# A change to a kernel

A Trainium2 kernel in Tile. Each change is traced through the code before it is run; then its result is given, and at the end why.

## The inputs

From the reference program:

~~~python
D_MODEL = 1024
BATCH = 1
SEQ = 256
DEPTH = 1
MEM_LEN = 256
CHUNK = 64
ML_HEADS = 4
ML_DV = D_MODEL // ML_HEADS
ML_DQK = ML_DV // 2
ML_QK_W = ML_HEADS * ML_DQK
ML_V_W = ML_HEADS * ML_DV
GDN_DK = 128
GDN_DV = 128
GDN_QK_HEADS = D_MODEL // GDN_DK
GDN_V_HEADS = 2 * GDN_QK_HEADS
GDN_QK_W = GDN_QK_HEADS * GDN_DK
GDN_V_W = GDN_V_HEADS * GDN_DV
GDN_CONV_CH = 2 * GDN_QK_W + GDN_V_W
CONV_K = 4
XA_HEADS = 4
XA_DH = D_MODEL // XA_HEADS
N_EXPERTS = 32
TOP_K = 4
D_EXPERT = D_MODEL
SWIGLU_LIMIT = 7.0
SWIGLU_ALPHA = 1.702
MOE_BLOCK = 256
DN_ALPHA = (2 * DEPTH) ** 0.25
DN_BETA = (8 * DEPTH) ** -0.25
LN_EPS = 1e-5
RMS_EPS = 1e-6
IN_SPLITS = (ML_QK_W, ML_QK_W, ML_V_W, ML_V_W, 2 * ML_HEADS,
             GDN_CONV_CH, GDN_V_W, GDN_V_HEADS, GDN_V_HEADS, D_MODEL, D_MODEL)
IN_W = sum(IN_SPLITS)
kernel_name = 'hybrid_mlstm_gdn_xattn_moe_deepnorm'
~~~

The reference program's inputs, by name, type and shape:

~~~text
x: float32 [1, 256, 1024]
mem: float32 [1, 256, 1024]
ln_in_g: float32 [1024]
ln_in_b: float32 [1024]
w_in: float32 [1, 1024, 11304]
ml_gate_bias: float32 [1, 8]
ml_norm_g: float32 [1, 1024]
gdn_conv_w: float32 [1, 4, 4096]
gdn_a_log: float32 [1, 16]
gdn_dt_bias: float32 [1, 16]
gdn_norm_g: float32 [1, 128]
w_branch_ml: float32 [1, 1024, 1024]
w_branch_gdn: float32 [1, 2048, 1024]
w_mix_out: float32 [1, 1024, 1024]
ln1_g: float32 [1, 1024]
ln1_b: float32 [1, 1024]
xa_wq: float32 [1, 1024, 1024]
xa_wk: float32 [1, 1024, 1024]
xa_wv: float32 [1, 1024, 1024]
xa_wo: float32 [1, 1024, 1024]
ln2_g: float32 [1, 1024]
ln2_b: float32 [1, 1024]
w_router: float32 [1, 1024, 32]
b_router: float32 [1, 32]
w_gu: float32 [1, 32, 1024, 2048]
b_gu: float32 [1, 32, 2048]
w_dn: float32 [1, 32, 1024, 1024]
b_dn: float32 [1, 32, 1024]
ln3_g: float32 [1, 1024]
ln3_b: float32 [1, 1024]
~~~

## The kernel

This version passes the check below. Parts that the changes do not touch are left out, as marked.

~~~python
from contextlib import ExitStack
import concourse.bass as bass
import concourse.tile as tile
from concourse import mybir
from concourse._compat import with_exitstack
F32 = mybir.dt.float32
F32R = mybir.dt.float32r
BF16 = mybir.dt.bfloat16
I32 = mybir.dt.int32
U32 = mybir.dt.uint32
AF = mybir.ActivationFunctionType
OP = mybir.AluOpType
AX = mybir.AxisListType
PSUM = bass.MemoryType.PSUM
DRAM = bass.MemoryType.DRAM
S = 256
D = 1024
KT = 8
CH = 64
NCH = S // CH
HQ = 8
HV = 16
MH = 4
NE = 32
CAP = 64
ALPHA = 2.0 ** 0.25
NEG = -1.0e30
RING = 20
ORD = "vmvvmvvmvvmvmmmm"
JY = 2
FILL = ["", "", "0", "gu", ""]
IY = 4
KD = (1, 1)
KQ = ((0, 1), (1, 1), (2, 1), (0, 0), (3, 1), (1, 0), (2, 0), (3, 0))
DS = 6
LN1Y = 2
GM_PRE = 3
R0 = 2
LY = 2
LY0 = 2
LY1 = 1
RY = [1, 0, 1, 2, 1, 1]
LK = 2
# ... lines 44 to 46 left out
    def __init__(self, w2d, r0, c0, x, tm=False, first=True, last=True, evac=None, before=None, after=None):
        self.w2d, self.r0, self.c0, self.x, self.tm = w2d, r0, c0, x, tm
        self.first, self.last, self.evac, self.before, self.after = first, last, evac, before, after
        self.ps, self.half_evac = None, None
@with_exitstack
def tile_layer(ctx: ExitStack, tc: tile.TileContext, A, out, stop=None):
# ... lines 53 to 57 left out
    const = ctx.enter_context(tc.tile_pool(name="const", bufs=1))
    keep = ctx.enter_context(tc.tile_pool(name="keep", bufs=1))
    dram = ctx.enter_context(tc.tile_pool(name="dram", bufs=1, space=DRAM))
    pctx = ctx.enter_context(ExitStack())
    psum = pctx.enter_context(tc.tile_pool(name="psum", bufs=1, space=PSUM))
    sm = ctx.enter_context(tc.tile_pool(name="small", bufs=2))
    rctx = ctx.enter_context(ExitStack())
    wpool = rctx.enter_context(tc.tile_pool(name="wpool", bufs=1, side="right"))
    act1 = rctx.enter_context(tc.tile_pool(name="act1", bufs=6, side="right"))
    tmp = rctx.enter_context(tc.tile_pool(name="tmp", bufs=9, side="right"))
    lctx = ctx.enter_context(ExitStack())
    act2 = lctx.enter_context(tc.tile_pool(name="act2", bufs=9))
    mk_pool = lctx.enter_context(tc.tile_pool(name="mix_small", bufs=1))
    def ps_proj(name):
        return psum.tile([128, 512], F32, name=name, tag="pp", bufs=3)
    def ps_misc(name):
        return psum.tile([128, 512], F32, name=name, tag="pt", bufs=5)
    def a1(shape, dt, name):
        return act1.tile(shape, dt, name=name, tag="a1")
    def a2(shape, dt, name):
        return act2.tile(shape, dt, name=name, tag="a2")
    def t2(shape, name, dt=F32):
        return tmp.tile(shape, dt, name=name, tag="t2")
    def bcast_row(dst, ap1d):
        nc.gpsimd.dma_start(dst, bass.AP(tensor=ap1d.tensor, offset=ap1d.offset, ap=[[0, 128], [1, D]]))
    def dump(t):
        nc.sync.dma_start(out[0].rearrange("(t p) d -> p t d", p=128), t)
    blocks = []
    sides = []
    def load(b, by_cols=False):
        b.raw = wpool.tile([128, KT, 256], F32, name="w_raw", tag="w_raw", bufs=2)
        b.hi, b.lo = [], []
        for c in range(2 if by_cols else 0):
            cs = slice(c * 128, (c + 1) * 128)
            nc.sync.dma_start(b.raw[:, :, cs],
                              b.w2d[b.r0:b.r0 + D, b.c0 + c * 128:b.c0 + (c + 1) * 128].rearrange("(k p) c -> p k c", p=128))
        for kh in range(0 if by_cols else 2):
            r0 = b.r0 + kh * 512
            nc.sync.dma_start(b.raw[:, 4 * kh:4 * kh + 4],
                              b.w2d[r0:r0 + 512, b.c0:b.c0 + 256].rearrange("(k p) c -> p k c", p=128))
    def split_part(b, c):
        if b.tm:
            shape, raw = [128, 4, 256], b.raw[:, 4 * c:4 * c + 4]
        else:
            shape, raw = [128, KT, 128], b.raw[:, :, c * 128:(c + 1) * 128]
        sp = wpool.tile([128, 2] + shape[1:], F32R, name="w_sp", tag="w_sp", bufs=4)
        hi, lo = sp[:, 0], sp[:, 1]
        nc.scalar.copy(hi, raw)
        nc.vector.tensor_sub(lo, raw, hi)
        b.hi.append(hi)
        b.lo.append(lo)
    def half(b, c, ks=None):
        xh, xl = b.x
        if b.ps is None:
            if b.last and not b.half_evac:
                b.ps = ps_proj("ps_proj").rearrange("p (c t) -> p c t", c=2)
            else:
# ... lines 115 to 117 left out
        for k in ks or range(KT):
            st, sp = b.first and k == 0, b.last and k == KT - 1
            if b.tm:
                wh, wl = b.hi[k // 4][:, k % 4], b.lo[k // 4][:, k % 4]
# ... lines 122 to 129 left out
    def step_sides():
        for g in list(sides):
            try:
                next(g)
            except StopIteration:
                sides.remove(g)
    def drain(g):
        if g in sides:
            for _ in g:
                pass
            sides.remove(g)
    def spawn(g):
        sides.append(g)
        try:
            next(g)
        except StopIteration:
            sides.remove(g)
        return g
    def run_blocks(seq, ahead=()):
        full = list(seq) + list(ahead)
        def get(i):
            return full[i] if i < len(full) else None
        prev = None
        for i, b in enumerate(seq):
            for c in range(2):
                if c == 0:
                    for j in (i, i + 1, i + 2):
                        nb = get(j)
                        if nb is not None and not hasattr(nb, "raw"):
                            load(nb)
                    while len(b.hi) < 2:
                        split_part(b, len(b.hi))
                nb = get(i + 1)
                while nb is not None and len(nb.hi) < (2 if nb.tm else c + 1):
                    split_part(nb, len(nb.hi))
                if c == 0 and b.before:
                    b.before()
                if not b.first and c == 0:
                    b.ps = full[i - 1].ps if i else prev_ps
                half(b, c)
                step_sides()
                if c == 0 and prev is not None and prev.last and prev.evac:
                    spawn(prev.evac(prev.ps))
                    prev = None
                if b.half_evac:
                    b.half_evac(b.ps[c], c)
            prev = b
        if prev is not None and prev.evac:
            spawn(prev.evac(prev.ps))
    def evac_now(gen):
        for _ in gen:
            pass
    ident = const.tile([128, 128], F32, name="ident")
    imj = const.tile([128, 128], F32, name="imj")
    nc.gpsimd.iota(imj, pattern=[[1, 128]], base=0, channel_multiplier=-1, allow_small_or_imprecise_dtypes=True)
    nc.vector.tensor_scalar(ident, imj, 0.0, None, op0=OP.is_equal)
    ones = const.tile([128, 128], F32, name="ones")
    nc.vector.memset(ones, 1.0)
    eps_ln = const.tile([128, 1], F32, name="eps_ln")
    nc.vector.memset(eps_ln, 1e-5)
    eps_rms = const.tile([128, 1], F32, name="eps_rms")
    nc.vector.memset(eps_rms, 1e-6)
    mt = a1([128, 2, D], F32, "mem_t")
    for c in range(2):
        for t in range(2):
            nc.sync.dma_start(mt[:, t, c * 512:(c + 1) * 512], mem2[t * 128:(t + 1) * 128, c * 512:(c + 1) * 512])
    hres = keep.tile([128, 2, D], F32, name="hres")
    def affine_col(dst, src, g, b, on_act):
        if on_act:
            nc.scalar.activation(dst, src, AF.Identity, bias=b, scale=g)
        else:
            nc.vector.tensor_scalar(dst, src, g, b, op0=OP.mult, op1=OP.add)
    def transpose_split(src, hi, lo, gb=None):
        for kp in range(KT // 2):
# ... lines 204 to 208 left out
            h = ps
            if gb is not None:
                h = t2([128, 2, S], "hT")
                for k in range(2):
# ... lines 213 to 217 left out
    def gen_affine(gb, g, b, n):
        bcast_row(gb[:, 0], g)
        bcast_row(gb[:, 1], b)
        for _ in range(n):
            yield
        for t in range(2):
            yield
            nc.vector.tensor_mul(hres[:, t], hres[:, t], gb[:, 0])
            yield
            nc.vector.tensor_add(hres[:, t], hres[:, t], gb[:, 1])
    def small_params():
        P = {}
# ... lines 230 to 232 left out
        rb = P["rb"] = mk_pool.tile([128, 2], F32, name="rb")
        nc.gpsimd.memset(rb, 0.0)
        def col(dst, ap, off, n, step):
            nc.gpsimd.dma_start(dst, bass.AP(tensor=ap.tensor, offset=ap.offset + off, ap=[[step, n], [1, 1]]))
# ... lines 237 to 241 left out
        P["smif"] = mk_pool.tile([128, KT, 8], F32, name="smif")
        P["sgab"] = mk_pool.tile([128, KT, 32], F32, name="sgab")
# ... lines 244 to 251 left out
    P = small_params()
# ... lines 253 to 256 left out
    mask128 = mk_pool.tile([128, 128], F32, name="mask128")
    nc.vector.tensor_scalar(mask128, imj, 0.0, NEG, op0=OP.is_lt, op1=OP.mult)
    mask_t = mk_pool.tile([128, CH], F32, name="mask_t")
    mask_n = mk_pool.tile([128, CH], F32, name="mask_n")
# ... lines 261 to 264 left out
    sel_m = mk_pool.tile([MH, MH, 128], F32, name="sel_m")
    nc.vector.tensor_copy(sel_m, ident[:MH, :MH][:, :, None].to_broadcast([MH, MH, 128]))
    sel_p = a2([16, HQ, 2, 64], F32, "sel_p")
    r16 = mk_pool.tile([16, 2, HQ], F32, name="r16")
    nc.vector.tensor_copy(r16, ident[:16, :16].rearrange("r (p h) -> r p h", p=2))
    nc.vector.tensor_copy(sel_p, r16.rearrange("r p h -> r h p")[:, :, :, None].to_broadcast([16, HQ, 2, 64]))
    rst = mk_pool.tile([96, 2, 3, HQ], F32, name="rst")
# ... lines 272 to 274 left out
    sgn = mk_pool.tile([128, 1], F32, name="sgn")
# ... lines 276 to 288 left out
    kT_d = dram.tile([128, KT * S], F32, name="kT_d")
    C = {}
    def gen_ln_in():
        st = sm.tile([128, 2, 2, 6], F32, name="ln_st0")
        mv = sm.tile([128, 2, 4], F32, name="ln_mv0")
        for _ in range(LY0):
            yield
        for t in range(2):
            for i in range(2):
                nc.vector.bn_stats(st[:, t, i], hres[:, t, i * 512:(i + 1) * 512])
            nc.vector.bn_aggr(mv[:, t, 0:2], st[:, t])
        nc.scalar.activation(mv[:, :, 2], mv[:, :, 1], AF.Sqrt, bias=eps_ln)
        nc.vector.reciprocal(mv[:, :, 3], mv[:, :, 2])
        for _ in range(LY1):
            yield
        for t in range(2):
            nc.vector.tensor_scalar(hres[:, t], hres[:, t], mv[:, t, 0:1], mv[:, t, 3:4], op0=OP.subtract, op1=OP.mult)
        pg = ps_misc("ps_gbin")
        nc.tensor.transpose(pg[:, :16], P["gb_r"], ident[:16, :16])
        gbc = mk_pool.tile([128, 16], F32, name="gbc_in")
        nc.vector.tensor_copy(gbc, pg[:, :16])
        for _ in range(LY):
            yield
        for i, _ in enumerate(transpose_split(hres, hT_hi, hT_lo, gbc)):
            if i % LK == LK - 1:
                yield
    def ev_xk(u):
        def f(ps):
            nc.scalar.copy(kT_sp[:, 2 * u:2 * u + 2], ps)
            if u == 3:
                nc.gpsimd.dma_start(kT_d, kT_sp.rearrange("p k t -> p (k t)"))
            return
            yield
        return f
    def gen_rows0():
        fac = C["fac"] = mk_pool.tile([128, 1], F32, name="fac")
# ... lines 325 to 331 left out
        cw = C["cw"] = mk_pool.tile([128, 4, 32], F32, name="cw")
        nc.vector.tensor_copy(cw, pv[:, 0:128].rearrange("p (j t) -> p j t", j=4))
        ng = C["ng"] = mk_pool.tile([128, 9], F32, name="ng")
# ... lines 335 to 337 left out
    def gen_rows():
# ... lines 339 to 344 left out
        stack = C["stack"] = mk_pool.tile([96, S], F32, name="stack")
        nc.vector.memset(stack, 0.0)
        L = slice(64, 112)
        R = a2([128, 8, S], F32, "row_tmp")
        rows, sp_u, sp_w, sp_l, cum, dmul = (R[:, i] for i in range(6))
        li = R[0:MH, 6]
        bcum = R[0:MH, 7]
        nc.vector.tensor_scalar(rows[L], ps[L, :S], rb[L, 0:1], sgn[L], op0=OP.add, op1=OP.mult)
        nc.vector.tensor_scalar(li, ps[0:4, :S], rb[0:4, 0:1], None, op0=OP.add)
        nc.scalar.activation(sp_w[L], rows[L], AF.Abs)
        nc.scalar.activation(sp_u[L], sp_w[L], AF.Exp, scale=-1.0)
        nc.vector.memset(dmul, 1.0)
        for c in range(NCH):
            nc.vector.memset(dmul[96:128, c * CH:c * CH + 1], 0.0)
        nc.vector.tensor_scalar(sp_w[L], sp_u[L], 1.0, None, op0=OP.add)
        for _ in range(RY[0]):
            yield
        nc.scalar.activation(sp_l[L], sp_w[L], AF.Ln)
        nc.vector.scalar_tensor_tensor(sp_u[L], sp_w[L], 1.0, sp_u[L], op0=OP.subtract, op1=OP.subtract)
        nc.vector.reciprocal(sp_w[L], sp_w[L])
        for _ in range(RY[1]):
# ... lines 366 to 372 left out
        for _ in range(RY[2]):
# ... lines 374 to 378 left out
        for _ in range(RY[3]):
# ... lines 380 to 386 left out
        gcol = C["gcol"] = mk_pool.tile([128, NCH, 3, HQ], F32, name="gcol")
        nc.vector.tensor_copy(gcol, pg)
        edec = C["edec"] = mk_pool.tile([128, NCH, HQ], F32, name="edec")
        nc.vector.tensor_sub(edec, gcol[:, :, 2], gcol[:, :, 0])
        nc.scalar.activation(edec, edec, AF.Exp)
        egam = C["egam"] = mk_pool.tile([128, NCH, HQ], F32, name="egam")
        nc.scalar.activation(egam, gcol[:, :, 0], AF.Exp)
        for _ in range(RY[4]):
# ... lines 395 to 398 left out
        mc = C["mc"] = mk_pool.tile([MH, S], F32, name="mc")
# ... lines 400 to 402 left out
        for _ in range(RY[5]):
# ... lines 404 to 413 left out
        egt = C["egt"] = mk_pool.tile([128, NCH, HV], F32, name="egt")
        nc.scalar.activation(egt, pe1, AF.Exp)
        mflo = C["mflo"] = mk_pool.tile([128, 2, MH], F32, name="mflo")
        nc.scalar.activation(mflo, pc[:, :, 1], AF.Exp, scale=-1.0)
        mcol = C["mcol"] = mk_pool.tile([128, 2, MH], F32, name="mcol")
# ... lines 419 to 443 left out
    ss = mk_pool.tile([128, NCH, 16], F32, name="ss")
    sel16 = mk_pool.tile([128, 31], F32, name="sel16")
    nc.gpsimd.memset(sel16, 0.0)
    nc.gpsimd.memset(sel16[:, 15:16], 1.0)
    b2 = mk_pool.tile([128, NCH, HQ], F32, name="b2")
    begam = mk_pool.tile([128, NCH, HQ], F32, name="begam")
    rbeta = mk_pool.tile([128, NCH, HQ], F32, name="rbeta")
    def conv_taps(ps, ch0):
        cw = C["cw"]
        y = t2([128, 2, S], "cv_y")
        for c in range(2):
            nc.scalar.activation(y[:, c], ps[:, c], AF.Copy, scale=cw[:, 3, ch0 + c:ch0 + c + 1])
        for j in range(1, 4):
            for c in range(2):
                nc.vector.scalar_tensor_tensor(y[:, c, j:], ps[:, c, :S - j], cw[:, 3 - j, ch0 + c:ch0 + c + 1],
                                               y[:, c, j:], op0=OP.mult, op1=OP.add)
        return y
# ... lines 461 to 508 left out
    def gen_kk():
        e_t, e_n, gcol = C["e_t"], C["e_n"], C["gcol"]
        yield
        t = sm.tile([128, NCH, HQ], F32, name="b2_t")
# ... lines 513 to 530 left out
    def gen_inv():
        a_n = C["e_n"]
        an2 = a_n.rearrange("p h c j -> p (h c) j")
        a_d = dram.tile([4, 32, 32, 32], F32, name="a_d")
# ... lines 535 to 544 left out
        for _ in range(4):
# ... lines 546 to 557 left out
        xt_d = dram.tile([4, 32, 32, 32], F32, name="xt_d")
        x_d = dram.tile([2, 32, 32, 32], F32, name="x_d")
# ... lines 560 to 570 left out
        for _ in range(IY):
# ... lines 572 to 610 left out
    oss = mk_pool.tile([128, NCH, HQ], F32, name="oss")
    def gen_scan():
# ... lines 613 to 616 left out
        for c in range(NCH):
            V = {}
            def key_state(g):
                gs = slice(4 * g, 4 * g + 4)
                p = ps_misc("ps_ks").rearrange("p (h d) -> p h d", h=4)
                for k in range(4):
                    for par in range(2):
                        nc.tensor.matmul(p[par * 64:par * 64 + 64, k], kq[g][:, k, c, 0], st[:, 4 * g + k, par],
                                         start=True, stop=True)
                t1 = t2([128, 4, 128], "sc_t")
                nc.vector.tensor_mul(t1, p, begam[:, c, gs][:, :, None].to_broadcast([128, 4, 128]))
                nc.vector.tensor_sub(vP[g][:, :, c], vP[g][:, :, c], t1)
# ... lines 629 to 688 left out
        t = sm.tile([128, NCH, HQ], F32, name="os_t")
# ... lines 690 to 704 left out
    M = {}
    def ev_mqk(u):
        def f(ps):
            if "qk" not in M:
                M["qk"] = a1([128, 2, MH, S], F32, "mqk")
            nc.scalar.activation(M["qk"][:, u // 2, 2 * (u % 2):2 * (u % 2) + 2], ps, AF.Copy,
                                 scale=1.0 if u < 2 else 128.0 ** -0.5)
            return
            yield
        return f
    def ev_mv(u):
        def f(ps):
            if "v" not in M:
                M["v"] = a1([128, 2, MH, 256], F32, "mvt")
            nc.scalar.copy(M["v"][:, :, u], ps)
            return
            yield
        return f
    def gen_mlstm():
        mqk, mvt, mc, mcol, mflo = M["qk"], M["v"], C["mc"], C["mcol"], C["mflo"]
        hm = M["h"] = a1([128, 2, D], F32, "hm")
        v4 = mk_pool.tile([128, 3, MH, 2], F32, name="ml_v")
        E = {}
# ... lines 728 to 774 left out
    def ev_gm(u):
        def f(ps):
            if "gm" not in M:
                M["gm"] = a1([128, KT, S], F32, "gm")
            nc.scalar.activation(M["gm"][:, 2 * u:2 * u + 2], ps, AF.Sigmoid)
            return
            yield
        return f
# ... lines 783 to 804 left out
    def ev_yml(u):
        def f(ps):
            m = M["gm"][:, 2 * u:2 * u + 2]
            nc.vector.tensor_mul(m, m, ps)
            return
            yield
        return f
    og = []
    def ev_gz(u):
        def f(ps):
            drain(C["scan"])
            if len(og) <= u // 4:
                og.append((a2([128, KT, S], F32R, f"og_hi{u // 4}"), a2([128, KT, S], F32R, f"og_lo{u // 4}")))
            sg = t2([128, 2, S], "gate_s")
            nc.scalar.activation(sg, ps, AF.Silu)
            hi, lo = og[u // 4]
            ks = slice(2 * (u % 4), 2 * (u % 4) + 2)
            nc.vector.tensor_mul(sg, sg, C["oT"][u // 4][:, ks])
            yield
            nc.scalar.copy(hi[:, ks], sg)
            nc.vector.tensor_sub(lo[:, ks], sg, hi[:, ks])
        return f
    mT = []
    def ev_gg(u):
        def f(ps):
            if "gg" not in M:
                M["gg"] = a1([128, 4, 2, S], F32, "gg")
            nc.scalar.activation(M["gg"][:, u], ps, AF.Sigmoid)
            return
            yield
        return f
    def ev_yg(u):
        def f(ps):
            if not mT:
                mT.extend([a1([128, KT, S], F32R, "mT_hi"), a1([128, KT, S], F32R, "mT_lo")])
            sg = M["gg"][:, u]
            ks = slice(2 * u, 2 * u + 2)
            for c in range(2):
                nc.vector.tensor_mul(sg[:, c], sg[:, c], ps[c])
            nc.vector.tensor_add(sg, sg, M["gm"][:, ks])
            nc.scalar.copy(mT[0][:, ks], sg)
            nc.vector.tensor_sub(mT[1][:, ks], sg, mT[0][:, ks])
            return
            yield
        return f
    LN = {}
    def ev_res(which, u):
        def f(ps, t=slice(0, 2)):
            if which not in LN:
                LN[which] = (sm.tile([128, 2, 4, 6], F32, name=f"ln_st{which}"), sm.tile([128, 2, 4], F32, name=f"ln_mv{which}"))
            cs = slice(u * 256, (u + 1) * 256)
            nc.vector.scalar_tensor_tensor(hres[:, t, cs], hres[:, t, cs], ALPHA, ps, op0=OP.mult, op1=OP.add)
            for i in (range(2) if isinstance(t, slice) else [t]):
                nc.vector.bn_stats(LN[which][0][:, i, u], hres[:, i, cs])
            return
            yield
        return f
    def ev_norm(which):
        def f(ps, t):
            for _ in ev_res(which, 3)(ps, t):
                pass
            st, mv = LN[which]
            nc.vector.bn_aggr(mv[:, t, 0:2], st[:, t])
            nc.scalar.activation(mv[:, t, 2:3], mv[:, t, 1:2], AF.Sqrt, bias=eps_ln)
            nc.vector.reciprocal(mv[:, t, 3:4], mv[:, t, 2:3])
            nc.vector.tensor_scalar(hres[:, t], hres[:, t], mv[:, t, 0:1], mv[:, t, 3:4], op0=OP.subtract, op1=OP.mult)
        return f
# ... lines 872 to 897 left out
    for i, _ in enumerate(transpose_split(mt, memT_hi, memT_lo)):
# ... lines 899 to 906 left out
    def start_kk():
        def g():
            yield from gen_kk()
            yield from gen_inv()
            while C.get("v_done", 0) < HQ:
                yield
            yield from gen_scan()
        C["scan"] = spawn(g())
    conv[10].before = start_kk
    def start_decay():
        spawn(gen_decay())
# ... lines 918 to 943 left out
    XA = {}
    def gen_mem2():
        mt2 = a1([128, 2, D], F32, "mem_t2")
        nc.gpsimd.dma_start(mt2, mem2.rearrange("(t p) d -> p t d", p=128))
        XA["m_hi"] = a1([128, KT, S], F32R, "memT2_hi")
        XA["m_lo"] = a1([128, KT, S], F32R, "memT2_lo")
        for _ in range(3):
            yield
        yield from transpose_split(mt2, XA["m_hi"], XA["m_lo"])
# ... lines 953 to 963 left out
    late = ctx.enter_context(tc.tile_pool(name="late", bufs=1, reuse_waits="tile"))
    ring1 = ctx.enter_context(tc.tile_pool(name="ring1", bufs=6, reuse_waits="tile"))
    xctx = ctx.enter_context(ExitStack())
    xa2 = xctx.enter_context(tc.tile_pool(name="xa2", bufs=3, reuse_waits="tile"))
    def ax(shape, dt, name):
        return xa2.tile(shape, dt, name=name, tag="ax")
    W = {"n": 0, "pool2": None, "t": {}}
    def load_expert_tile():
        n = W["n"]
        if n >= NE * 12:
            return
        W["n"] += 1
        e, i = divmod(n, 12)
        r = n if n < RING - 1 else (list(range(8)) + [RING - 1] + list(range(8, RING - 1)))[(n - RING + 1) % RING]
        if r < 6:
            w = ring1.tile([128, 2 * D], F32, name="ew1", tag="ew1")
        elif r < 12:
            w = a1([128, 2 * D], F32, "ew2")
        elif r < 14:
            w = wpool.tile([128, 2 * D], F32, name="ew3", tag="w_raw", bufs=2)
        elif r < 18:
            w = wpool.tile([128, 2 * D], F32, name="ew4", tag="w_sp", bufs=4)
        else:
            w = W["pool2"].tile([128, 2 * D], F32, name="ew5", tag="ew5")
        if i < 8:
            nc.sync.dma_start(w, A["w_gu"][0, e, i * 128:(i + 1) * 128, :])
        else:
            k = i - 8
            for q in range(2) if n == NE * 12 - 1 else [slice(0, 2)]:
                nc.sync.dma_start(w.rearrange("p (k c) -> p k c", k=2)[:, q],
                                  A["w_dn"][0, e, k * 256:(k + 1) * 256, :].rearrange("(k p) c -> p k c", p=128)[:, q])
        W["t"][e, i] = w
    gbr = late.tile([32, 128], F32, name="gbr")
    for i, nm in enumerate(("ln1_g", "ln1_b", "ln2_g", "ln2_b")):
        nc.gpsimd.dma_start(gbr[8 * i:8 * i + 8], A[nm].rearrange("o (k p) -> (o k) p", p=128))
    gbc = late.tile([128, 32], F32, name="gbc")
    wr = late.tile([128, KT, NE], F32, name="wr")
    nc.gpsimd.dma_start(wr, A["w_router"][0].rearrange("(k p) e -> p k e", p=128))
    br = late.tile([1, NE], F32, name="br")
    nc.gpsimd.dma_start(br, A["b_router"])
    bgu = late.tile([128, 512], F32, name="bgu")
    for g in range(4):
        nc.gpsimd.dma_start(bgu[g * 32:(g + 1) * 32], A["b_gu"][0, :, g * 512:(g + 1) * 512])
    bdn = late.tile([128, 512], F32, name="bdn")
# ... lines 1008 to 1010 left out
    io32 = late.tile([128, NE], F32, name="io32")
    nc.gpsimd.iota(io32, pattern=[[1, NE]], base=0, channel_multiplier=0, allow_small_or_imprecise_dtypes=True)
    io64 = late.tile([128, CAP], F32, name="io64")
    nc.gpsimd.iota(io64, pattern=[[1, CAP]], base=1, channel_multiplier=0, allow_small_or_imprecise_dtypes=True)
    tri = late.tile([128, 128], BF16, name="tri")
    nc.vector.tensor_scalar(tri, imj, 0.0, None, op0=OP.is_gt)
    ones_b = late.tile([128, 128], BF16, name="ones_b")
    nc.vector.memset(ones_b, 1.0)
    def affine2(dst, src, k, on_act):
        affine_col(dst, src, gbc[:, 16 + k:17 + k], gbc[:, 24 + k:25 + k], on_act)
    def gen_ln1():
        pg2 = ps_misc("ps_g2")
        nc.tensor.transpose(pg2[:, :32], gbr, ident[:32, :32])
        nc.vector.tensor_copy(gbc, pg2[:, :32])
        hi = XA["h_hi"] = a1([128, KT, S], F32R, "h1T_hi")
        lo = XA["h_lo"] = a1([128, KT, S], F32R, "h1T_lo")
        for _ in range(LN1Y):
            yield
        yield from transpose_split(hres, hi, lo, gbc)
        kT = XA["kT"] = a1([128, KT, S], F32, "kT")
        nc.gpsimd.dma_start(kT.rearrange("p k t -> p (k t)"), kT_d)
        yield from gen_affine(ax([128, 2, D], F32, "ln1_gb"), A["ln1_g"], A["ln1_b"], 6)
    RT = {}
    def gen_router():
        wrg = RT["w"] = late.tile([128, KT, NE], F32, name="wrg")
# ... lines 1036 to 1040 left out
        rb = RT["b"] = late.tile([1, NE], F32, name="rbias")
# ... lines 1042 to 1048 left out
    def ev_xv(u):
        def f(ps):
            if "v" not in XA:
                XA["v"] = a1([128, 2, D], F32, "xv")
            nc.scalar.copy(XA["v"][:, :, u * 256:(u + 1) * 256], ps)
            return
            yield
        return f
    def attention(hd, q):
        kT = XA["kT"]
        if "o" not in XA:
            XA["o"] = (ax([128, KT, S], F32R, "xoT_hi"), ax([128, KT, S], F32R, "xoT_lo"))
        pss = ps_misc("ps_xs").rearrange("p (t m) -> p t m", t=2)
        pb = t2([128, 2, S], "x_p")
        v4 = sm.tile([128, 2, 4], F32, name="x_v")
# ... lines 1064 to 1068 left out
        for t in range(2):
            nc.scalar.activation(pb[:, t], pss[:, t], AF.Exp, bias=v4[:, t, 0:1], accum_out=v4[:, t, 1:2])
        nc.vector.reciprocal(v4[:, :, 2], v4[:, :, 1])
        for t in range(2):
            nc.vector.tensor_scalar(pb[:, t], pb[:, t], v4[:, t, 2:3], None, op0=OP.mult)
# ... lines 1074 to 1089 left out
    def ev_xq(u):
        def f(ps):
            q = t2([128, 2, S], "x_q")
            nc.scalar.activation(q, ps, AF.Copy, scale=1.0 / 16.0)
            yield
            yield from attention(u, q)
        return f
# ... lines 1097 to 1099 left out
    def fetch(to):
        def f():
            if W["n"] < to:
                load_expert_tile()
        return f
    def fetch_all(to):
        def f():
            while W["n"] < to:
                load_expert_tile()
        return f
    for b in xv_b + xq_b:
        b.before = fetch(6)
# ... lines 1112 to 1114 left out
    run_blocks(xv_b[:3], att[:2])
    while "kT" not in XA:
        next(g_ln1)
    for b in xq_b:
# ... lines 1119 to 1122 left out
    for b in wo_b[:2]:
        b.ps = [(ps_proj if b is wo_b[0] else ps_misc)("ps_proj%d" % c)[:, :256] for c in range(2)]
    load(wo_b[2])
    fetch_all(10)()
# ... lines 1127 to 1160 left out
    moe = ctx.enter_context(tc.tile_pool(name="moe", bufs=1, reuse_waits="tile"))
    W["pool2"] = ctx.enter_context(tc.tile_pool(name="ring4", bufs=2, reuse_waits="tile"))
    zT = W["pool2"].tile([128, KT, S], F32, name="zT", tag="ew5")
    fetch_all(RING - 1)()
    def m2(shape, name, dt=F32):
        return tmp.tile(shape, dt, name=name, tag="t2")
    z = hres
    def to_zT(t, ps2):
        for kq in range(2):
            ps = ps2[kq].rearrange("p (k t) -> p k t", k=4)
            for k in range(4):
                kk = 4 * kq + k
                nc.tensor.transpose(ps[:, k], z[:, t, kk * 128:(kk + 1) * 128], ident)
            (nc.vector.tensor_copy if t and kq else nc.scalar.copy)(zT[:, 4 * kq:4 * kq + 4, t * 128:(t + 1) * 128], ps)
    def logits(t, ps):
        nc.tensor.matmul(ps[:, :NE], ones[0:1, :], RT["b"], start=True, stop=False)
        for k in range(KT):
            nc.tensor.matmul(ps[:, :NE], zT[:, k, t * 128:(t + 1) * 128], RT["w"][:, k], start=False, stop=k == KT - 1)
        return ps[:, :NE]
# ... lines 1180 to 1182 left out
    psum = ctx.enter_context(tc.tile_pool(name="psum2", bufs=1, space=PSUM, reuse_waits="tile"))
    pacc = [[psum.tile([128, 512], F32, name=f"pacc{t}{n}") for n in range(2)] for t in range(2)]
    def ps_x(name):
        return psum.tile([128, 512], F32, name=name, tag="px", bufs=2)
    def ps_gu(name):
        return psum.tile([128, 512], F32, name=name, tag="pgu", bufs=2)
    top = moe.tile([128, 2, 8], F32, name="top")
    tix = moe.tile([128, 2, 8], U32, name="tix")
    oh4 = moe.tile([128, 2, 4, NE], F32, name="oh4")
    rtb = moe.tile([128, 2, NE], BF16, name="rtb")
    def residual(t, n):
        for k in range(4):
            nc.tensor.matmul(pacc[t][n][:, k * 128:(k + 1) * 128], zT[:, 4 * n + k, t * 128:(t + 1) * 128],
                             RT["dg"][n][:, k], start=k == 0, stop=False, skip_group_check=True)
    def gu_bias(e, i):
        w = ps_gu("ps_u" if i else "ps_g")
        for n in range(2):
            g = 2 * i + n
            nc.tensor.matmul(w[n * 64:n * 64 + 64],
                             ident[g * 32:(g + 1) * 32, g * 32 + e:g * 32 + e + 1].to_broadcast([NE, CAP]),
                             bgu[g * 32:(g + 1) * 32], start=True, stop=False,
                             tile_position=(g * 32, n * 64))
        return w
    gu0 = []
    def fill(i):
        for c in FILL[i]:
            if c in "gu":
                gu0.append(gu_bias(0, "gu".index(c)))
            else:
                residual(*divmod(int(c), 2))
# ... lines 1213 to 1217 left out
    for t in range(2):
        nc.vector.max(top[:, t], lg[t])
        nc.vector.max_index(tix[:, t], top[:, t], lg[t])
        nc.vector.tensor_tensor(oh4[:, t], io32[:, None, :].to_broadcast([128, 4, NE]),
                                tix[:, t, 0:4][:, :, None].to_broadcast([128, 4, NE]), op=OP.is_equal)
        with nc.allow_low_precision("counts of 0 and 1"):
            nc.vector.tensor_reduce(rtb[:, t], oh4[:, t].rearrange("p k e -> p e k"), axis=AX.X, op=OP.add)
    fill(2)
    pp = ps_x("ps_pos")[:, :3 * NE].rearrange("p (t e) -> p t e", t=3)
# ... lines 1227 to 1231 left out
    pos = moe.tile([128, 2, NE], F32, name="pos")
    nc.vector.scalar_tensor_tensor(pos, pp[:, 0:2], 1.0, rtb, op0=OP.add, op1=OP.mult)
    EB = 2
    XG = {}
    def gather(b, part=slice(0, EB)):
        if b not in XG:
            XG[b] = (moe.tile([128, 2, EB, CAP], F32, name="oh"), moe.tile([128, KT, EB, CAP], F32, name="xg"))
# ... lines 1239 to 1253 left out
    cnt = moe.tile([128, NE], F32, name="cnt")
# ... lines 1255 to 1258 left out
    w4 = moe.tile([128, 2, 4], F32, name="w4")
    wsum = moe.tile([128, 2, 2], F32, name="wsum")
    nc.vector.tensor_tensor(w4, top[:, :, 0:4], top[:, :, 0:1].to_broadcast([128, 2, 4]), op=OP.subtract)
    nc.scalar.activation(w4, w4, AF.Exp)
    nc.vector.tensor_reduce(wsum[:, :, 0], w4, axis=AX.X, op=OP.add)
    nc.vector.reciprocal(wsum[:, :, 1], wsum[:, :, 0])
    nc.vector.tensor_mul(w4, w4, wsum[:, :, 1:2].to_broadcast([128, 2, 4]))
    for t in range(2):
        nc.vector.tensor_mul(oh4[:, t], oh4[:, t], w4[:, t][:, :, None].to_broadcast([128, 4, NE]))
    gate = moe.tile([128, 2, NE], F32, name="gate")
    nc.vector.tensor_reduce(gate, oh4.rearrange("p t k e -> p t e k"), axis=AX.X, op=OP.add)
    ov = moe.tile([128, NE], F32, name="ov")
    nc.vector.tensor_scalar(ov, cnt, float(CAP), None, op0=OP.is_gt)
    zr32 = moe.tile([128, NE], F32, name="zr32")
    nc.vector.memset(zr32, 0.0)
    rank = moe.tile([128, NE], F32, name="rank")
    nc.vector.tensor_tensor_scan(rank, zr32, ov, 0.0, op0=OP.add, op1=OP.add)
    nov = moe.tile([1, 1], I32, name="nov")
    nc.vector.tensor_copy(nov, rank[0:1, NE - 1:NE])
    gov = moe.tile([128, 2, NE], F32, name="gov")
    nc.vector.scalar_tensor_tensor(gov, pos, float(CAP), gate, op0=OP.is_gt, op1=OP.mult)
    def gates_transposed():
        pgt = ps_x("ps_gT")
        gT = m2([128, S], "gT")
        g2 = m2([128, 2, 2, 64], "g2")
        nc.vector.memset(g2, ALPHA)
        nc.vector.tensor_copy(g2[:, :, :, 0:NE], gate[:, :, None, :].to_broadcast([128, 2, 2, NE]))
        for t in range(2):
            nc.tensor.transpose(pgt[:, t * 128:(t + 1) * 128], g2[:, t].rearrange("p a e -> p (a e)"), ident)
        nc.vector.tensor_copy(gT, pgt[:, :S])
        return gT
    def swiglu(pg, pu):
        g = m2([128, 512], "sw_g")
        nc.vector.tensor_scalar(g, pg, 7.0, None, op0=OP.min)
        sg = m2([128, 512], "sw_s")
        nc.scalar.activation(sg, g, AF.Sigmoid, scale=1.702)
        u = m2([128, 512], "sw_u")
        nc.vector.tensor_scalar(u, pu, 7.0, -7.0, op0=OP.min, op1=OP.max)
        nc.vector.scalar_tensor_tensor(g, u, 1.0, g, op0=OP.add, op1=OP.mult)
        nc.vector.tensor_mul(g, g, sg)
        return g
    def combine(e, ct, y):
        for t in range(2):
            for n in range(2):
                q = slice(n * 64, n * 64 + 64)
                nc.tensor.matmul(pacc[t][n], ct[q, t * 128:(t + 1) * 128], y[q], start=False, stop=e == NE - 1,
                                 skip_group_check=True)
    st3 = moe.tile([128, 2, 2, 6], F32, name="ln_st3")
    mv3 = moe.tile([128, 2, 2], F32, name="ln_mv3")
    sd3 = moe.tile([128, 4], F32, name="ln_sd3")
    def ln3_stats():
        for t in range(2):
            for n in range(2):
                nc.vector.bn_stats(st3[:, t, n], pacc[t][n])
            nc.vector.bn_aggr(mv3[:, t], st3[:, t])
        nc.scalar.activation(sd3[:, 0:2], mv3[:, :, 1], AF.Sqrt, bias=eps_ln)
        nc.vector.reciprocal(sd3[:, 0:2], sd3[:, 0:2])
        nc.vector.scalar_tensor_tensor(sd3[:, 2:4], mv3[:, :, 0], -1.0, sd3[:, 0:2], op0=OP.mult, op1=OP.mult)
    def overflow(ovt, brow, ovw):
        hT, aT = ovt[:, 0], ovt[:, 1]
        cur = moe.tile([128, 1], F32, name="cur")
        nc.vector.memset(cur, 1.0)
        sel = moe.tile([128, NE], F32, name="ov_sel")
        gc = moe.tile([128, 4], F32, name="ov_gc")
        scr = moe.tile([128, NE], F32, name="ov_scr")
        eid = moe.tile([1, 1], I32, name="ov_eid")
        n_ov = nc.values_load(nov[0:1, 0:1], min_val=0, max_val=NE)
        with tc.For_i(0, n_ov, 1):
            nc.vector.scalar_tensor_tensor(sel, rank, cur, ov, op0=OP.is_equal, op1=OP.mult)
            nc.vector.tensor_scalar(cur, cur, 1.0, None, op0=OP.add)
            for t in range(2):
                nc.vector.scalar_tensor_tensor(scr, gov[:, t], 1.0, sel, op0=OP.mult, op1=OP.mult,
                                               accum_out=gc[:, t:t + 1])
            nc.vector.scalar_tensor_tensor(scr, io32, 1.0, sel, op0=OP.mult, op1=OP.mult, accum_out=gc[:, 2:3])
            nc.vector.tensor_copy(eid, gc[0:1, 2:3])
            ev = nc.sync.value_load(eid[0:1, 0:1], min_val=0, max_val=NE - 1)
            nc.sync.dma_start(brow, A["b_gu"][0, bass.ds(ev, 1)])
            nw = 0
            for t in range(2):
                for k in range(0, KT, 4):
                    ps = ps_x("ov_hT")
                    for i in range(4):
                        nc.tensor.transpose(ps[:, i * 128:(i + 1) * 128], z[:, t, (k + i) * 128:(k + i + 1) * 128], ident)
                    for i in range(4):
                        affine2(hT[:, k + i], ps[:, i * 128:(i + 1) * 128], k + i, bool(i % 2))
                for j in range(2):
                    pgu = [ps_gu("ov_g"), ps_gu("ov_u")]
                    for i in range(2):
                        c0 = i * D + j * 512
                        nc.tensor.matmul(pgu[i], ones[0:1, :], brow[:, c0:c0 + 512], start=True, stop=False)
                    for k in range(KT):
                        w = ovw[nw % 2].rearrange("p (i c) -> p i c", i=2)[:, :, :512]
                        nw += 1
                        src = A["w_gu"][0, bass.ds(ev, 1), k * 128:(k + 1) * 128, :]
                        src = src.rearrange("o p (i c) -> p (o i) c", i=2)[:, :, j * 512:(j + 1) * 512]
                        nc.sync.dma_start(w, src)
                        for i in range(2):
                            nc.tensor.matmul(pgu[i], hT[:, k], w[:, i], start=False, stop=k == KT - 1)
                    a = swiglu(pgu[0], pgu[1])
                    pa = ps_x("ov_pa")
                    for b in range(4):
                        nc.tensor.transpose(pa[:, b * 128:(b + 1) * 128], a[:, b * 128:(b + 1) * 128], ident)
                    nc.scalar.copy(aT[:, 4 * j:4 * j + 4].rearrange("p b s -> p (b s)"), pa)
                py = [ps_gu("ov_y0"), ps_gu("ov_y1")]
                for k in range(KT):
                    w = ovw[nw % 2][:, :D]
                    nw += 1
                    nc.sync.dma_start(w, A["w_dn"][0, bass.ds(ev, 1), k * 128:(k + 1) * 128, :].rearrange("o p c -> (o p) c"))
                    for n in range(2):
                        nc.tensor.matmul(py[n], aT[:, k], w[:, n * 512:(n + 1) * 512], start=k == 0, stop=k == KT - 1)
                for n in range(2):
                    ysb = m2([128, 512], "ov_ys")
                    nc.scalar.activation(ysb, py[n], AF.Copy, scale=gc[:, t:t + 1])
                    nc.vector.tensor_add(pacc[t][n], pacc[t][n], ysb)
            ln3_stats()
    pend = None
    def expert(e):
        nonlocal pend
        oh, xg = XG[e // EB]
        ei = e % EB
        wt = W["t"]
        og = m2([128, 2, 2, CAP], "ohg")
        for t in range(2):
            nc.vector.tensor_scalar(og[:, t], oh[:, t, ei:ei + 1].to_broadcast([128, 2, CAP]),
                                    gate[:, t, e:e + 1], None, op0=OP.mult)
        pg, pu = [gu_bias(e, i) for i in range(2)] if e else gu0
        for k in range(KT):
            for w, c0 in ((pg, 0), (pu, D)):
                for n in range(2):
                    nc.tensor.matmul(w[n * 64:n * 64 + 64], xg[:, k, ei], wt[e, k][:, c0 + n * 512:c0 + (n + 1) * 512],
                                     start=False, stop=k == KT - 1)
            if e == 0 and k == 4:
                gT = gates_transposed()
            if e == NE - 1 and k == 2:
                combine(*pend)
                pend = None
        a = swiglu(pg, pu)
        if pend:
            combine(*pend)
        elif e == 0:
            for t in range(2):
                for n in range(2):
                    if str(2 * t + n) not in "".join(FILL):
                        residual(t, n)
                    q = slice(n * 64, n * 64 + 33)
                    nc.tensor.matmul(pacc[t][n], gT[q, t * 128:(t + 1) * 128], bdn[q], start=False, stop=False,
                                     skip_group_check=True)
        if e == 0:
            gather(0, slice(1, EB))
        elif ei == EB - 1 and e + 1 < NE:
            gather(e // EB + 1)
        pa = ps_x("ps_aT")
        for b in range(4):
            nc.tensor.transpose(pa[:, b * 128:(b + 1) * 128], a[:, b * 128:(b + 1) * 128], ident)
        aT = m2([128, 4, 2, CAP], "aT")
        nc.scalar.copy(aT.rearrange("p b n s -> p (b n s)"), pa)
        pc = ps_x("ps_ct")
        for t in range(2):
            nc.tensor.transpose(pc[:, t * 128:(t + 1) * 128], og[:, t].rearrange("p a s -> p (a s)"), ident)
        ct = m2([128, S], "ct")
        nc.vector.tensor_copy(ct, pc[:, :S])
        py = ps_x("ps_y")
        for k in range(KT):
            wd = wt[e, 8 + k // 2].rearrange("p (k c) -> p k c", k=2)[:, k % 2]
            for n in range(2):
                nc.tensor.matmul(py[n * 64:n * 64 + 64], aT[:, k % 4, k // 4], wd[:, n * 512:(n + 1) * 512],
                                 start=k == 0, stop=k == KT - 1)
        y = m2([128, 512], "y")
        nc.scalar.copy(y, py)
        pend = (e, ct, y)
    for e in range(NE):
        while W["n"] < min(NE * 12, 12 * (e + 1) + RING - (e == 0)):
            load_expert_tile()
        if e == NE - 1:
            gb3 = ring1.tile([128, 2, D], F32, name="ln3_gb", tag="ew1")
            for i, nm in enumerate(("ln3_g", "ln3_b")):
                row = A[nm]
                nc.sync.dma_start(gb3[:, i], bass.AP(tensor=row.tensor, offset=row.offset, ap=[[0, 128], [1, D]]))
            yo = a1([128, 2, D], F32, "yo")
            ovt = a1([128, 2, KT, 128], F32, "ov_t")
            brow = a1([128, 2 * D], F32, "ov_b")[0:1]
            ovw = [a1([128, 2 * D], F32, "ov_w") for _ in range(2)]
        expert(e)
    combine(*pend)
    ln3_stats()
    overflow(ovt, brow, ovw)
    for t in range(2):
        for n in range(2):
            ns = slice(n * 512, (n + 1) * 512)
            nc.scalar.activation(yo[:, t, ns], pacc[t][n], AF.Identity, bias=sd3[:, 2 + t:3 + t], scale=sd3[:, t:t + 1])
            nc.vector.tensor_mul(yo[:, t, ns], yo[:, t, ns], gb3[:, 0, ns])
            (nc.gpsimd if t != n else nc.vector).tensor_add(yo[:, t, ns], yo[:, t, ns], gb3[:, 1, ns])
            nc.sync.dma_start(out[0, t * 128:(t + 1) * 128, ns], yo[:, t, ns])
_INS = ['x', 'mem', 'ln_in_g', 'ln_in_b', 'w_in', 'ml_gate_bias', 'ml_norm_g', 'gdn_conv_w', 'gdn_a_log',
        'gdn_dt_bias', 'gdn_norm_g', 'w_branch_ml', 'w_branch_gdn', 'w_mix_out', 'ln1_g', 'ln1_b',
        'xa_wq', 'xa_wk', 'xa_wv', 'xa_wo', 'ln2_g', 'ln2_b', 'w_router', 'b_router', 'w_gu', 'b_gu',
        'w_dn', 'b_dn', 'ln3_g', 'ln3_b']
def kernel(**inputs):
# ... lines 1457 to 1463 left out
    for name in _INS:
        a = _np.ascontiguousarray(inputs[name])
        arrays[f"in_{name}_dram"] = a
        aps[name] = nc.dram_tensor(f"in_{name}_dram", a.shape, _mybir.dt.from_np(a.dtype), kind="ExternalInput").ap()
    out = nc.dram_tensor("out_0_dram", (1, S, D), _mybir.dt.from_np(_np.dtype("float32")), kind="ExternalOutput").ap()
# ... lines 1469 to 1473 left out
~~~

## The check

Each version is built for the chip and then run in the instruction-level simulator with its race detector on. The run must end, and the outputs must be finite and agree with the reference within bounds. A version can fail by a data race, a semaphore race, a deadlock, NaN or inf, wrong values, a read of memory that it has not written, or a refusal by the build. The simulator fills memory that was never written with NaN and refuses most reads of bytes that still belong to an earlier tile. Tile gives a tile its slot at its first write; tiles of one tag take their slots in the order in which the code first writes them, while other ready work may be reordered; a deadlock over slots is found when the kernel is built. The race detector takes semaphore waits and drains, with what follows from them, as order. Queue order serves between TensorE's matmuls and transposes, except in the row-tile case below; on another engine it does not order a compute instruction's write after an earlier compute instruction's read, whatever the distance. It also counts as data races, when nothing orders them, two engines on one PSUM bank and 32-partition quadrant, reads included; two matmuls from different row tiles of one tiling mode into one bank and quadrant; and two Pool instructions in which different Q7 cores both read or both write the same 16 partitions, the cores being counted from each operand's start partition. A wait on an engine's compute instruction covers its earlier compute instructions. Most reads of SBUF or PSUM bytes last written under another tensor's name are refused, padding included.

## Change 1, to the kernel above

~~~diff
--- before.py
+++ after.py
@@ -28,6 +28,8 @@
 RING = 20
 ORD = "vmvvmvvmvvmvmmmm"
 JY = 2
+CK = 2
+CT = (0,)
 FILL = ["", "", "0", "gu", ""]
 IY = 4
 KD = (1, 1)
@@ -1297,32 +1299,21 @@
         nc.vector.scalar_tensor_tensor(g, u, 1.0, g, op0=OP.add, op1=OP.mult)
         nc.vector.tensor_mul(g, g, sg)
         return g
-    def combine(e, ct, y):
-        for t in range(2):
+    def combine(e, ct, y, ts=range(2)):
+        for t in ts:
             for n in range(2):
                 q = slice(n * 64, n * 64 + 64)
                 nc.tensor.matmul(pacc[t][n], ct[q, t * 128:(t + 1) * 128], y[q], start=False, stop=e == NE - 1,
                                  skip_group_check=True)
     st3 = moe.tile([128, 2, 2, 6], F32, name="ln_st3")
     mv3 = moe.tile([128, 2, 2], F32, name="ln_mv3")
-    sd3 = moe.tile([128, 4], F32, name="ln_sd3")
-    def ln3_stats():
-        for t in range(2):
-            for n in range(2):
-                nc.vector.bn_stats(st3[:, t, n], pacc[t][n])
-            nc.vector.bn_aggr(mv3[:, t], st3[:, t])
-        nc.scalar.activation(sd3[:, 0:2], mv3[:, :, 1], AF.Sqrt, bias=eps_ln)
-        nc.vector.reciprocal(sd3[:, 0:2], sd3[:, 0:2])
-        nc.vector.scalar_tensor_tensor(sd3[:, 2:4], mv3[:, :, 0], -1.0, sd3[:, 0:2], op0=OP.mult, op1=OP.mult)
-    def overflow(ovt, brow, ovw):
+    sd3 = moe.tile([128, 2], F32, name="ln_sd3")
+    def overflow(n_ov, cur, ovt, brow, ovw):
         hT, aT = ovt[:, 0], ovt[:, 1]
-        cur = moe.tile([128, 1], F32, name="cur")
-        nc.vector.memset(cur, 1.0)
         sel = moe.tile([128, NE], F32, name="ov_sel")
         gc = moe.tile([128, 4], F32, name="ov_gc")
         scr = moe.tile([128, NE], F32, name="ov_scr")
         eid = moe.tile([1, 1], I32, name="ov_eid")
-        n_ov = nc.values_load(nov[0:1, 0:1], min_val=0, max_val=NE)
         with tc.For_i(0, n_ov, 1):
             nc.vector.scalar_tensor_tensor(sel, rank, cur, ov, op0=OP.is_equal, op1=OP.mult)
             nc.vector.tensor_scalar(cur, cur, 1.0, None, op0=OP.add)
@@ -1370,7 +1361,6 @@
                     ysb = m2([128, 512], "ov_ys")
                     nc.scalar.activation(ysb, py[n], AF.Copy, scale=gc[:, t:t + 1])
                     nc.vector.tensor_add(pacc[t][n], pacc[t][n], ysb)
-            ln3_stats()
     pend = None
     def expert(e):
         nonlocal pend
@@ -1389,12 +1379,11 @@
                                      start=False, stop=k == KT - 1)
             if e == 0 and k == 4:
                 gT = gates_transposed()
-            if e == NE - 1 and k == 2:
-                combine(*pend)
-                pend = None
+            if e == NE - 1 and k == CK:
+                combine(*pend, CT)
         a = swiglu(pg, pu)
         if pend:
-            combine(*pend)
+            combine(*pend, range(2) if e < NE - 1 else [t for t in range(2) if t not in CT])
         elif e == 0:
             for t in range(2):
                 for n in range(2):
@@ -1415,7 +1404,8 @@
         pc = ps_x("ps_ct")
         for t in range(2):
             nc.tensor.transpose(pc[:, t * 128:(t + 1) * 128], og[:, t].rearrange("p a s -> p (a s)"), ident)
-        ct = m2([128, S], "ct")
+        cy = a1([128, S + 512], F32, "cy") if e == NE - 2 else None
+        ct = m2([128, S], "ct") if cy is None else cy[:, :S]
         nc.vector.tensor_copy(ct, pc[:, :S])
         py = ps_x("ps_y")
         for k in range(KT):
@@ -1423,32 +1413,49 @@
             for n in range(2):
                 nc.tensor.matmul(py[n * 64:n * 64 + 64], aT[:, k % 4, k // 4], wd[:, n * 512:(n + 1) * 512],
                                  start=k == 0, stop=k == KT - 1)
-        y = m2([128, 512], "y")
+        y = m2([128, 512], "y") if cy is None else cy[:, S:]
         nc.scalar.copy(y, py)
         pend = (e, ct, y)
     for e in range(NE):
         while W["n"] < min(NE * 12, 12 * (e + 1) + RING - (e == 0)):
             load_expert_tile()
         if e == NE - 1:
+            cur = moe.tile([128, 1], F32, name="cur")
+            nc.vector.memset(cur, 1.0)
+            yo = a1([128, 2, D], F32, "yo")
+            ovt = a1([128, 2, KT, 128], F32, "ov_t")
+            brow = a1([128, 2 * D], F32, "ov_b")[0:1]
+            ovw = [a1([128, 2 * D], F32, "ov_w") for _ in range(2)]
+            overflow(n_ov, cur, ovt, brow, ovw)
             gb3 = ring1.tile([128, 2, D], F32, name="ln3_gb", tag="ew1")
             for i, nm in enumerate(("ln3_g", "ln3_b")):
                 row = A[nm]
                 nc.sync.dma_start(gb3[:, i], bass.AP(tensor=row.tensor, offset=row.offset, ap=[[0, 128], [1, D]]))
-            yo = a1([128, 2, D], F32, "yo")
-            ovt = a1([128, 2, KT, 128], F32, "ov_t")
-            brow = a1([128, 2 * D], F32, "ov_b")[0:1]
-            ovw = [a1([128, 2 * D], F32, "ov_w") for _ in range(2)]
         expert(e)
+        if e == 0:
+            n_ov = nc.values_load(nov[0:1, 0:1], min_val=0, max_val=NE)
     combine(*pend)
-    ln3_stats()
-    overflow(ovt, brow, ovw)
+    for t in range(2):
+        for n in range(2):
+            nc.vector.bn_stats(st3[:, t, n], pacc[t][n])
+        nc.vector.bn_aggr(mv3[:, t], st3[:, t])
+        nc.scalar.activation(sd3[:, t:t + 1], mv3[:, t, 1:2], AF.Sqrt, bias=eps_ln)
+        nc.vector.reciprocal(sd3[:, t:t + 1], sd3[:, t:t + 1])
+    nb3 = moe.tile([128, 1], F32, name="ln_nb3")
+    nc.vector.scalar_tensor_tensor(nb3, mv3[:, 1, 0:1], -1.0, sd3[:, 1:2], op0=OP.mult, op1=OP.mult)
     for t in range(2):
         for n in range(2):
             ns = slice(n * 512, (n + 1) * 512)
-            nc.scalar.activation(yo[:, t, ns], pacc[t][n], AF.Identity, bias=sd3[:, 2 + t:3 + t], scale=sd3[:, t:t + 1])
-            nc.vector.tensor_mul(yo[:, t, ns], yo[:, t, ns], gb3[:, 0, ns])
-            (nc.gpsimd if t != n else nc.vector).tensor_add(yo[:, t, ns], yo[:, t, ns], gb3[:, 1, ns])
-            nc.sync.dma_start(out[0, t * 128:(t + 1) * 128, ns], yo[:, t, ns])
+            v = yo[:, t, ns]
+            if t and n == 0:
+                nc.scalar.activation(v, pacc[t][n], AF.Identity, bias=nb3, scale=sd3[:, t:t + 1])
+                nc.gpsimd.tensor_mul(v, v, gb3[:, 0, ns])
+                nc.gpsimd.tensor_add(v, v, gb3[:, 1, ns])
+            else:
+                nc.vector.scalar_tensor_tensor(v, pacc[t][n], mv3[:, t, 0:1], gb3[:, 0, ns],
+                                               op0=OP.subtract, op1=OP.mult)
+                nc.vector.scalar_tensor_tensor(v, v, sd3[:, t:t + 1], gb3[:, 1, ns], op0=OP.mult, op1=OP.add)
+            nc.sync.dma_start(out[0, t * 128:(t + 1) * 128, ns], v)
 _INS = ['x', 'mem', 'ln_in_g', 'ln_in_b', 'w_in', 'ml_gate_bias', 'ml_norm_g', 'gdn_conv_w', 'gdn_a_log',
         'gdn_dt_bias', 'gdn_norm_g', 'w_branch_ml', 'w_branch_gdn', 'w_mix_out', 'ln1_g', 'ln1_b',
         'xa_wq', 'xa_wk', 'xa_wv', 'xa_wo', 'ln2_g', 'ln2_b', 'w_router', 'b_router', 'w_gu', 'b_gu',
~~~

### Trace

1. The hunks, in order.
- Constants `CK = 2`, `CT = (0,)` are added.
- `combine` gains `ts`; `ln3_stats` goes; `sd3` shrinks to `[128, 2]`; `cur` and `n_ov` become arguments of `overflow`.
- The loop body loses `ln3_stats()`.
- Expert 31 combines expert 30 in two parts: t=0 at k=2, t=1 after `swiglu`.
- Expert 30 takes `ct` and `y` from one tile `cy`, `[128, 768]` f32, tag "a1".
- `overflow` (a `For_i` touching `pacc`, tags "px", "pgu", "t2", "a1") moves before `expert(31)`; `gb3` (tag "ew1") is loaded after it; `n_ov` is loaded after `expert(0)`.
- The tail computes statistics per t, adds `nb3`, and splits the normalisation over VectorE, ScalarE and GpSimd.

2. The ring of weight tiles. The code loads while `W["n"] < min(384, 12*(e+1) + 20 - (e == 0))`. For e=0 the limit is 31, for e=29 it is 380, and for e=30 and e=31 it is 384. All weights are therefore written, in code order, before `expert(30)`.

For n ≥ 19, `r` is the list [0..7, 19, 8..18] at index (n−19) % 20. Indices 0–5 go to ring1. Indices 6, 7, 9, 10, 11, 12 give r = 6..11 and go to "a1". Index 8 goes to pool2, 13–14 to "w_raw", 15–18 to "w_sp", and 19 (r=18) to pool2.

3. Where experts 30 and 31 sit.
- Expert 30 is n=360..371, indices 1..12. n=360–364 are in ring1, n=365 and 366 in "a1", n=367 in pool2, n=368–371 in "a1". That is six "a1" tiles, equal to `bufs=6` of `act1`.
- Expert 31 is n=372..383, indices 13..19 then 0..4: "w_raw" twice, "w_sp" four times, pool2 once, ring1 five times (n=379–383). It has no "a1" tile.

The six "a1" slots thus empty during `expert(30)`, which agrees with the passing code placing five new "a1" tiles at e=31.

4. Does `cy` get a slot without a cycle? Its first write is `nc.vector.tensor_copy(ct, pc[:, :S])`. This follows the gate/up matmuls in code order, which are the last readers of n=365 and 366 (`wt[30, 5]`, `wt[30, 6]`). Two slots are free by then, and those matmuls do not depend on `cy`. `cy` needs 3072 bytes per partition, under the 8192 of a weight tile. The down matmuls then release n=368–371. No cycle forms here.

5. How many "a1" tiles are live across the loop? `cy` is read by both parts of `combine` inside `expert(31)`, so it stays live. Inside the loop `ovt`, `brow`, `ovw[0]` and `ovw[1]` are first written. That makes five. `yo` is first written in the tail and takes the sixth slot. Even with all six counted together, the count is 6 of 6.

6. Tag "t2", `bufs=9`. The loop body allocates `sw_g`, `sw_s`, `sw_u` four times and `ov_ys` four times, 16 tiles in all. Had `ct` and `y` of expert 30 stayed in "t2", they would be held across the loop until `expert(31)`. With `cy`, every "t2" tile of expert 30 (`ohg`, `sw_*`, `aT`) has its last reader inside `expert(30)`. Expert 29's `ct` and `y` are read by `combine(*pend, range(2))` in `expert(30)`. The loop starts with all nine slots releasable.

7. What else is live across the loop?
- `XG[15]`: `gather(e // EB + 1)` ran at e=29, and none runs at e=30 (ei=0) or e=31. `oh` and `xg` sit in `moe` under their own names, which the loop does not use. The body of `gather` is left out.
- "px" and "pgu", 2 banks each: `pg`, `pu`, `pa`, `pc`, `py` of expert 30 are all read out within that expert, `py` by `nc.scalar.copy(y, py)`. `gu_bias(31, i)` comes after the loop. The total stays 4 + 2 + 2 = 8 banks.
- Expert 31's weights wait only on readers in experts 29 and 30. n=383 takes the ring1 slot of n=363, and n=378 that of an earlier pool2 tile; all these readers precede the loop in code.
- `gb3` follows n=379–383 and needs the slot of n=364, released by `expert(30)`. It is the sixth of six.

8. The accumulator: does the loop now disturb the open groups? `nc.vector.tensor_add(pacc[t][n], pacc[t][n], ysb)` now lands before the combines of experts 30 and 31, which use `start=False`. The Trainium skill, PSUM — Partial Sum Buffer, states that VectorE writes neither set nor clear the written-bits, and that a later matmul without the first flag adds onto engine-written data where the bit is set. `residual` clears each bank once (`start=k == 0`) and its four matmuls cover all 512 columns on 128 partitions. The `start=True` matmuls of the loop write `pgu` and `py`, which are other banks. The bits stay set, so the sum is the same in the new order. The write is fp32 with one PSUM tensor input. With `n_ov` = 0 the body does not run at all. The same page allows a synchronised read in the middle of a group; Tile places waits between VectorE and TensorE on one `pacc` tile.

9. The split combine. At e=31, k=2, `combine(30, ct, y, (0,))` writes `pacc[0][0]` from rows 0–63 and `pacc[0][1]` from rows 64–127. After `swiglu`, `pend` is still set and the list is [1]. Expert 30 is added once per bank. For e<31 the call passes `range(2)`; at e=0 `pend` is None and the `elif` runs. The final `combine(*pend)` has e=31 and `stop=True`. `combine` writes each bank from one row tile only, fixed by n.

10. `n_ov` is bound after `expert(0)`, long after `tensor_copy(nov, ...)`, and `nov` is not rewritten. The registers now stay held through 30 unrolled experts, which print no other value load. The Trainium skill does not say how many registers exist. `cur` is set to 1.0 before the loop and written nowhere else outside it.

11. The tail's writers and readers. `sd3[:, t:t+1]` is written by Sqrt, then by `reciprocal`, for t=0 and 1. `nb3` = −mean₁ · rstd₁ reads `mv3[:, 1, 0:1]` and `sd3[:, 1:2]`, both written. The statistics now follow all additions, so dropping them from the loop loses nothing.

12. The tail's arithmetic. For (t=1, n=0) the result is (x·rstd − mean·rstd)·g + b. For the other three it is ((x − mean)·g)·rstd + b, the same value up to rounding. The first `scalar_tensor_tensor` has one PSUM input, an SBUF pointer scalar and an SBUF tensor, all from partition 0.

13. Engine conflicts in the tail. ScalarE reads `pacc[1][0]` after `nb3`, which VectorE issues after its `bn_stats` of that bank; VectorE's later reads go to the other three banks. The two GpSimd instructions touch SBUF only. The Trainium skill, GPSIMD Engine Reference, warns that consecutive Pool instructions are no barrier between cores. Here every operand starts at partition 0, so each core reads the 16 partitions it wrote, and the data dependency is one Tile tracks.

14. Weighing. No step found a fault. The riskiest new accesses are the matmuls onto `pacc` after the loop's VectorE write, closed by `start=k == 0` in `residual` being the only clear of those banks, and the "a1" count, closed by the `cy` line at 6 of 6 slots. Remaining doubt lies in slot handling around a dynamic loop with tiles live across it, which would show as a deadlock or refusal at build. The forecast is a pass.

Verdict before the run: it passes the check (chance of passing: 77 in 100).

### Result

The version passed the check.

## Why change 1 passed

A near version deadlocked:

~~~text
DeadlockException: Deadlock detected!
Tile sw_g_10648 (needed by I-10574, BassTileLoopBlock from kernel.py::1317) is waiting for a slot of tag 't2' of pool 'tmp' (bufs=9); only 2 of that tag's slots are held (by ct_10539, y_10558), but this control-flow block can't start until as many are free as its body uses.
If the tiles on a line above must be live at the same time, raise bufs= for their tag or give some of them another tag.
  line 1475, in kernel: with _tile.TileContext(nc) as tc:
~~~

From that version to this one:

~~~diff
--- before.py
+++ after.py
@@ -1405,5 +1405,6 @@
         for t in range(2):
             nc.tensor.transpose(pc[:, t * 128:(t + 1) * 128], og[:, t].rearrange("p a s -> p (a s)"), ident)
-        ct = m2([128, S], "ct")
+        cy = a1([128, S + 512], F32, "cy") if e == NE - 2 else None
+        ct = m2([128, S], "ct") if cy is None else cy[:, :S]
         nc.vector.tensor_copy(ct, pc[:, :S])
         py = ps_x("ps_y")
@@ -1413,5 +1414,5 @@
                 nc.tensor.matmul(py[n * 64:n * 64 + 64], aT[:, k % 4, k // 4], wd[:, n * 512:(n + 1) * 512],
                                  start=k == 0, stop=k == KT - 1)
-        y = m2([128, 512], "y")
+        y = m2([128, 512], "y") if cy is None else cy[:, S:]
         nc.scalar.copy(y, py)
         pend = (e, ct, y)
@@ -1420,8 +1421,4 @@
             load_expert_tile()
         if e == NE - 1:
-            gb3 = ring1.tile([128, 2, D], F32, name="ln3_gb", tag="ew1")
-            for i, nm in enumerate(("ln3_g", "ln3_b")):
-                row = A[nm]
-                nc.sync.dma_start(gb3[:, i], bass.AP(tensor=row.tensor, offset=row.offset, ap=[[0, 128], [1, D]]))
             cur = moe.tile([128, 1], F32, name="cur")
             nc.vector.memset(cur, 1.0)
@@ -1431,4 +1428,8 @@
             ovw = [a1([128, 2 * D], F32, "ov_w") for _ in range(2)]
             overflow(n_ov, cur, ovt, brow, ovw)
+            gb3 = ring1.tile([128, 2, D], F32, name="ln3_gb", tag="ew1")
+            for i, nm in enumerate(("ln3_g", "ln3_b")):
+                row = A[nm]
+                nc.sync.dma_start(gb3[:, i], bass.AP(tensor=row.tensor, offset=row.offset, ap=[[0, 128], [1, D]]))
         expert(e)
         if e == 0:
~~~

The change moves `overflow`, a `tc.For_i` block, in front of `expert(31)`. Expert 30's `ct` and `y` are written before that block and read only after it, by `combine(*pend, CT)` and by the t=1 call after `swiglu`. They stay live across the loop.

The deciding rule comes from the message: a control-flow block "can't start until as many are free as its body uses". The body allocates `sw_g`, `sw_s` and `sw_u` four times each and `ov_ys` four times, 16 tiles of tag 't2', more than its 9 slots.

In the near version `ct = m2([128, S], "ct")` and `y = m2([128, 512], "y")` held two of those slots (`ct_10539`, `y_10558`). That left 7 free. `sw_g_10648` waited for a slot that only instructions after the loop would release.

The line `cy = a1([128, S + 512], F32, "cy") if e == NE - 2 else None` moves both into one "a1" tile, so no 't2' tile crosses the loop. Tag "a1" then counts `cy`, `ovt`, `brow`, two `ovw` and `yo`: 6 of `bufs=6`. In the original kernel the same `m2` lines were safe because `overflow` ran after the final `combine(*pend)`.

The trace in hindsight. Step 6 decided it: it counted 16 't2' tiles against 9 slots and named `cy` as the line that frees the two held ones. Step 5's count, 6 of 6 "a1" slots, closed the cost of that move.

Step 7 rested on the left-out body of `gather`. Step 10 left the registers held for `n_ov` open, and step 14 left slot handling around the loop open; the build accepted both. Step 8's VectorE add before later matmuls runs only if `n_ov` exceeds 0; no message gives that value, so the pass may not exercise it. On the chip: not run.

To carry over. When a dynamic loop block is moved earlier, list every tile written before it and read after it, by tag. For each tag the body also allocates, check that `bufs` minus the held tiles that the body does not use still covers what the body uses or, where the body uses more tiles than `bufs` (16 against 9 here), that no such tile is held across the block, since the block needs those slots free before it starts.
